# A change to a kernel

A Trainium2 kernel in Tile. Each change is traced through the code before it is run; then its result is given, and at the end why.

## The inputs

From the reference program:

~~~python
D_MODEL = 1024
BATCH = 1
SEQ = 512
DEPTH = 2
DEC_BATCH = 1
DEC_SEQ = 256
PAST_LEN = 128
N_MIXERS = 2
N_ATTN_LAYERS = (DEPTH + 1) // 2
N_CONV_LAYERS = DEPTH // 2
HEAD_DIM = 64
N_HEADS = D_MODEL // HEAD_DIM
N_KV_HEADS = N_HEADS // 4
Q_PER_KV = N_HEADS // N_KV_HEADS
WINDOW = 128
BLOCK = 128
N_BUCKETS = 32
MAX_DISTANCE = 128
CONV_WIDTH = 3
D_FF = 4 * D_MODEL
PLE_DIM = 256
EPS = 1e-6
NEG_INF = -1e30
kernel_name = "hybrid_swa_shortconv_encoder"
_drawn_inputs = setup_inputs
def setup_inputs(seed: int = 0) -> dict:
    key = jax.random.key(seed)
    ks = jax.random.split(key, 20)
    f32 = jnp.float32
    D = D_MODEL
    qkv_w = (N_HEADS + 2 * N_KV_HEADS) * HEAD_DIM
    def nrm(k, shape, scale):
        return jax.random.normal(k, shape, f32) * scale
    return {
        "x_prompt": nrm(ks[0], (BATCH, SEQ, D), 1.0),
        "x_sample": nrm(ks[1], (DEC_BATCH, DEC_SEQ, D), 1.0),
        "p_prompt": nrm(ks[2], (DEPTH, BATCH, SEQ, PLE_DIM), 1.0),
        "p_sample": nrm(ks[3], (DEPTH, DEC_BATCH, DEC_SEQ, PLE_DIM), 1.0),
        "rel_bias": nrm(ks[4], (N_BUCKETS, N_HEADS), 0.3),
        "attn_w_qkv": nrm(ks[5], (N_ATTN_LAYERS, D, qkv_w), D ** -0.5),
        "attn_w_o": nrm(ks[6], (N_ATTN_LAYERS, N_HEADS * HEAD_DIM, D), (N_HEADS * HEAD_DIM) ** -0.5),
        "attn_sink": nrm(ks[7], (N_ATTN_LAYERS, N_HEADS), 0.5),
        "conv_w_in": nrm(ks[8], (N_CONV_LAYERS, D, 3 * D), D ** -0.5),
        "conv_w": nrm(ks[9], (N_CONV_LAYERS, CONV_WIDTH, D), CONV_WIDTH ** -0.5),
        "conv_w_out": nrm(ks[10], (N_CONV_LAYERS, D, D), D ** -0.5),
        "mlp_w_up": nrm(ks[11], (DEPTH, D, D_FF), D ** -0.5),
        "mlp_w_down": nrm(ks[12], (DEPTH, D_FF, D), D_FF ** -0.5),
        "ple_w_gate": nrm(ks[13], (DEPTH, D, D), D ** -0.5),
        "ple_w_proj": nrm(ks[14], (DEPTH, PLE_DIM, D), PLE_DIM ** -0.5),
        "norm_mix": 1.0 + nrm(ks[15], (DEPTH, D), 0.05),
        "norm_mlp": 1.0 + nrm(ks[16], (DEPTH, D), 0.05),
        "norm_ple": 1.0 + nrm(ks[17], (DEPTH, D), 0.05),
        "final_norm": 1.0 + nrm(ks[18], (D,), 0.05),
    }
def setup_inputs(seed=0):
    import zlib
    import numpy as np
    out = dict(_drawn_inputs(seed))
    spreads = {}
    factors = {'attn_sink': 54.835, 'norm_ple': 6.243}
    for name, (base, spread) in spreads.items():
        noise = np.random.default_rng([zlib.crc32(name.encode()), seed]).standard_normal(out[name].shape)
        drawn = base * np.exp(spread * noise) if base else spread * noise
        out[name] = __import__('jax').numpy.asarray(drawn.astype(out[name].dtype))
    for name, factor in factors.items():
        out[name] = (out[name] * factor).astype(out[name].dtype)
    return out
~~~

## The kernel

This version passes the check below. Parts that the changes do not touch are left out, as marked.

~~~python
import itertools
from contextlib import ExitStack
import numpy as np
import concourse.bass as bass
import concourse.tile as tile
from concourse import mybir
from concourse._compat import with_exitstack
from concourse.masks import make_identity
F32 = mybir.dt.float32
F32R = mybir.dt.float32r
AF = mybir.ActivationFunctionType
ALU = mybir.AluOpType
PSUM = bass.MemoryType.PSUM
DRAM = bass.MemoryType.DRAM
P = 128
D = 1024
KB = D // P
SEQS = (512, 256)
T = sum(SEQS)
HEADS, KV, HD = 16, 4, 64
REP = HEADS // KV
FF = 4096
EPS = 1e-6
NEG = -1e30
CH = 1024
BM, BS, BO, BT, BL = 1, 3, 1, 2, 5
NA = 1
FG = 4
NG = FF // (FG * P)
H = T // 2
SKEW = 511
ROWS = 32
EXP_LN = "natural_log_exp_and_others"
BACC = dict(dynamic_dma_scratch_size=512)
@with_exitstack
def trunk_kernel(ctx: ExitStack, tc: tile.TileContext, a: dict, out: bass.AP):
    nc = tc.nc
    act, dve, pe = nc.scalar, nc.vector, nc.tensor
    const = ctx.enter_context(tc.tile_pool(name="const", bufs=1))
    main = ctx.enter_context(tc.tile_pool(name="main", bufs=1))
    slots = ctx.enter_context(tc.tile_pool(name="slots", bufs=1))
    wp = ctx.enter_context(tc.tile_pool(name="wp", bufs=2))
    stat = ctx.enter_context(tc.tile_pool(name="stat", bufs=1))
    dram = ctx.enter_context(tc.tile_pool(name="dram", bufs=1, space=DRAM))
    act.preload_act_table_set(EXP_LN)
    tmp, turn, shift = None, 0, 0
    vec = const.tile([P, 7 * KB + 3 * KB], F32, name="vec")
    def gain(i, m):
        return vec[:, i * KB + m : i * KB + m + 1]
    def tap(t, m):
        return vec[:, (7 + t) * KB + m : (7 + t) * KB + m + 1]
    sink = const.tile([P, HEADS], F32, name="sink")
    ident = const.tile([P, P], F32, name="ident")
    make_identity(nc, ident[:])
    ones32 = const.tile([P, P], F32, name="ones32")
    dve.memset(ones32[:], 1.0)
    ones = const.tile([P, P], F32R, name="ones")
    dve.tensor_copy(ones[:], ones32[:])
    eps = const.tile([P, 1], F32, name="eps")
    dve.memset(eps[:], EPS)
    def split(hi, lo, src):
        first = act.activation(hi, src, AF.Copy)
        dve.tensor_tensor(lo, src, hi.bitcast(F32), ALU.subtract)
        return first.ins
    def fetch(src):
        raw = wp.tile([P, CH], F32, name="wraw", bufs=3)
        nc.sync.dma_start(raw[:, : src.shape[1]], src)
        return raw
    def weight(src, n, raw=None, tag="w"):
        m = CH if src is None else src.shape[1]
        if raw is None:
            raw = fetch(src)
        pool, bufs = (wp, 2) if tag == "w" else (more, 1)
        hi, lo = (pool.tile([P, CH], F32R, tag=f"{tag}{p}", name=f"{tag}{p}", bufs=bufs) for p in ("hi", "lo"))
        split(hi[:, :m], lo[:, :m], raw[:, :m])
        return blocks(hi[:, :m], n), blocks(lo[:, :m], n)
    BANKS = {"A": 4, "C": 2, "B": 2}
    def bank(tag, name):
        return psum.tile([P, 512], F32, tag=tag, name=name, bufs=BANKS[tag])
    def fresh(name="mm", n=1, tag=None):
        nonlocal shift
        if tag is None:
            shift += 1
            tag = "ACAB"[shift % 4]
        return bank(tag, name) if n == 1 else [bank(tag, name) for _ in range(n)]
    def both(name="mm", tag=None):
        return [t[:, :H] for t in fresh(name, 2, tag)]
    def pieces(ps):
        return [(t, H * i, H * i + H) for i, t in enumerate(ps)]
    def group2(ps, terms, first=True, last=True):
        n = len(terms)
        for i, (wh, wl, xh, xl) in enumerate(terms):
            for j, (w, x) in enumerate(((wh, xh), (wh, xl), (wl, xh))):
                for t, o, e in pieces(ps):
                    pe.matmul(t, lhsT=w, rhs=x[:, o:e], start=first and i == 0 and j == 0, stop=last and i == n - 1 and j == 2)
    def group(ps, terms, tokens=T):
        n = len(terms)
        for i, (wh, wl, xh, xl) in enumerate(terms):
# ... lines 99 to 109 left out
    def slot(i, name, dt=F32R, n=T):
        return (slots if i < 32 else more).tile([P, n], dt, tag=f"S{i}", name=name)
    def big(name, dt=F32):
        nonlocal turn
        if more is None:
            return tmp.tile([P, T], dt, tag="t", name=name)
        turn += 1
        return tmp.tile([P, T], dt, tag=f"q{turn % 6}", name=name, bufs=1)
    def terms_of(w, xs, col=0):
        hi, lo = w
        c = slice(col, col + P)
        return [(wh[:, c], wl[:, c], xh, xl) for wh, wl, xh, xl in zip(hi, lo, *xs)]
    def blocks(t, n):
        m = t.shape[1] // n
        return [t[:, i * m : (i + 1) * m] for i in range(n)]
    class Norm:
        n = T
        def __init__(self, i, name, places, acc, rstd=None):
            self.i, self.name, self.places, self.rplace = i, name, places, rstd
            self.xs = [], []
            self.acc = slot(acc, f"acc_{name}", F32)[:, : self.n]
        def block(self, m, xb):
            g = gain(self.i, m)
            hi, lo = (slot(self.places[8 * p + m], f"xs_{self.name}") for p in range(2))
            self.xs[0].append(hi[:])
            self.xs[1].append(lo[:])
            act.activation(hi[:], xb, AF.Copy, scale=g)
            dve.scalar_tensor_tensor(lo[:], xb, g, hi[:].bitcast(F32), ALU.mult, ALU.subtract)
            self.square(m, xb)
        def square(self, m, xb):
            if m == 0:
                act.activation(self.acc, xb, AF.Square)
            else:
                sq = self.temp("sq")
                act.activation(sq, xb, AF.Square)
                dve.tensor_tensor(self.acc, self.acc, sq, ALU.add)
        def temp(self, name, dt=F32):
            if more is not None:
                return big(name, dt)[:, : self.n]
            return tmp.tile([P, T], dt, tag="n", name=name, bufs=3)[:, : self.n]
        aside = temp
        ready = False
        def acc_parts(self):
            ah, al = self.aside("ah", F32R), self.aside("al", F32R)
            self.last = split(ah, al, self.acc)
            return ah, al
        def table(self):
            if not self.ready:
                with tc.issue_after(self.last):
                    act.preload_act_table_set(EXP_LN)
            self.ready = True
        def sum_squares(self, psum, also=None, parts=None, tag=None):
# ... lines 162 to 168 left out
            if more is None:
                t = psum.tile([P, 1024], F32, tag="mm", name="ss")
# ... lines 171 to 177 left out
        def rstd(self, psum, ss=None):
            for step in self.rstd_steps(psum, ss):
                step()
            return self.r
        def rstd_steps(self, psum, ss=None):
# ... lines 183 to 186 left out
            def logs():
                self.table()
                for t, o, e in ss:
                    dve.tensor_scalar(v[:, o:e], t, 1.0 / D, EPS, ALU.mult, ALU.add)
                for t, o, e in ss:
                    act.activation(ln[:, o:e], t, AF.Ln, scale=1.0 / D, bias=eps[:])
                act.activation(y, ln, AF.Exp, scale=-0.5)
                act.activation(ln, y, AF.Square)
            def newton():
                dve.scalar_tensor_tensor(v, ln, -0.5, v, ALU.mult, ALU.mult)
            def result():
                if self.rplace is None:
                    self.r = stat.tile([P, n], F32, tag="rstd", name=f"rstd_{self.name}")[:]
                else:
                    self.r = slot(self.rplace, f"rstd_{self.name}", F32)[:, :n]
                dve.scalar_tensor_tensor(self.r, v, 1.5, y, ALU.add, ALU.mult)
            return [logs, newton, result]
    QS7 = {"w11": "x11", "s1": "t1", "s2": "t2", "w12": "x21", "s3": "t3", "s4": "x22", "w22": "t4"}
    class Norm7(Norm):
        def __init__(self, i, name, places, aside, acc, rstd=None, spare={}):
            super().__init__(i, name, places, acc, rstd)
            self.spare = spare
            self.free, self.x12 = list(places), list(aside)
            self.xs = {k: {} for k in (*QS7.values(), "x12")}
        def place(self):
            return slot(self.free.pop(0), "xs7")
        def aside(self, name, dt=F32):
            if name in self.spare:
                return slot(self.spare[name], name, dt)[:]
            return self.temp(name, dt)
# ... lines 217 to 231 left out
        def block(self, m, xb):
            self.plain_block(m, xb)
            self.square(m, xb)
        def combine(self, m):
            return self.copied(m, m + KB // 2).steps()
        def copied(self, *ms):
            self.q = getattr(self, "q", [])
            for m in ms:
                q = big("q")
                act.activation(q[:], x(m), AF.Copy, scale=gain(self.i, m))
                self.q.append(q)
            if len(self.q) == 2:
                (q1, q2), self.q = self.q, []
                return Sums(q1, q2, [self.free.pop(0) for _ in range(4)], self.xs, m % (KB // 2))
    class Sums:
        def __init__(self, q1, q2, places, xs, m):
            self.q1, self.q2, self.places, self.xs, self.m = q1, q2, places, xs, m
        def keep(self, t, names):
            for j, k in enumerate(names):
                self.xs[k][self.m] = tuple(p[:, j * H : j * H + H] for p in t)
        def t13(self):
            q1, q2 = self.q1, self.q2
            dve.tensor_tensor(q1[:, :H], q1[:, :H], q1[:, H:], ALU.subtract)
            dve.tensor_tensor(q1[:, H:], q2[:, H:], q1[:, H:], ALU.subtract)
        def t42(self):
            q1, q2 = self.q1, self.q2
            dve.scalar_tensor_tensor(q2[:, H:], q1[:, :H], -1.0, q2[:, H:], ALU.mult, ALU.subtract)
            dve.scalar_tensor_tensor(q2[:, :H], q2[:, H:], -1.0, q2[:, :H], ALU.mult, ALU.subtract)
        def high(self, i):
            t = [slot(self.places[2 * i + p], "t7") for p in range(2)]
            act.activation(t[0][:], (self.q1, self.q2)[i][:], AF.Copy)
            self.keep(t, (("t1", "t3"), ("t4", "t2"))[i])
            self.t = self.t + [t] if i else [t]
        def low(self, i):
            hi, lo = self.t[i]
            dve.tensor_tensor(lo[:], (self.q1, self.q2)[i][:], hi[:].bitcast(F32), ALU.subtract)
        def steps(self):
            return [
                self.t13,
                lambda: self.high(0),
                self.t42,
                lambda: self.high(1),
                lambda: self.low(0),
                lambda: self.low(1),
            ]
    class Acts(Sums):
        def highx(self, i):
            q = (self.q1, self.q2)[i]
            if i == 0:
                t = slot(self.places[4], "act")
                self.x1 = t[:, :H], t[:, H:]
                act.activation(t[:, :H], q[:, :H], AF.Copy)
                self.xs["x11"][self.m] = self.x1
            else:
                self.x2 = [slot(self.places[5 + p], "act") for p in range(2)]
                act.activation(self.x2[0][:], q[:], AF.Copy)
                self.keep(self.x2, ("x21", "x22"))
        def lowx(self, i):
            if i == 0:
                hi, lo = self.x1
                dve.tensor_tensor(lo, self.q1[:, :H], hi.bitcast(F32), ALU.subtract)
            else:
                hi, lo = self.x2
                dve.tensor_tensor(lo[:], self.q2[:], hi[:].bitcast(F32), ALU.subtract)
    class Weights7:
        def __init__(self, src1, src2, plain=False):
            self.plain = plain
            self.raw = [fetch(src1), fetch(src2)]
            self.w, self.parts, self.due = {}, {}, set()
            if not plain:
                self.s = [more.tile([P, CH], F32, tag=f"sum{i}", name="sum", bufs=1) for i in range(2)]
        def sums32(self):
            (r1, r2), a = self.raw, self.s[0]
            dve.tensor_tensor(a[:, :512], r1[:, :512], r2[:, :512], ALU.add)
            dve.tensor_tensor(a[:, 512:], a[:, :512], r2[:, 512:], ALU.add)
        def sums14(self):
            (r1, r2), (a, b) = self.raw, self.s
            dve.tensor_tensor(b[:, :512], r2[:, :512], r2[:, 512:], ALU.add)
            dve.tensor_tensor(b[:, 512:], r1[:, 512:], a[:, 512:], ALU.add)
        def high(self, group):
            self.due.add(group)
            names = self.GROUPS[group]
            if group in ("s32", "s14"):
                src = self.s[group == "s14"][:]
            else:
                src = self.raw[group != "direct"][:, CH - 512 * len(names) :]
            n = len(names) * 512
            if group == "s32" or (self.plain and group == "direct"):
                tag = "z"
            else:
                tag = "v" if group == "w22" else None
            if tag is None:
                hi, lo = (wp.tile([P, CH], F32R, name=f"w{p}", bufs=2) for p in ("hi", "lo"))
            else:
                hi, lo = (more.tile([P, n], F32R, tag=f"{tag}{p}", name=f"{tag}{p}", bufs=1) for p in ("hi", "lo"))
            act.activation(hi[:], src, AF.Copy)
            self.parts[group] = hi, lo, src
            for i, k in enumerate(names):
                c = slice(512 * i, 512 * i + 512)
                self.w[k] = hi[:, c], lo[:, c]
        def low(self, group):
            if group not in self.due:
                return
            self.due.remove(group)
            hi, lo, src = self.parts[group]
            dve.tensor_tensor(lo[:], src, hi[:].bitcast(F32), ALU.subtract)
        def split(self, group):
            self.high(group)
            self.low(group)
        GROUPS = {
            "direct": ("w11", "w12"),
            "second": ("w21", "w22"),
            "s32": ("s3", "s2"),
            "s14": ("s1", "s4"),
            "w22": ("w22",),
        }
    def product7(ps, w, key, xs, start, step=P, col=0):
        hi, lo = w.w[key]
        rhs = xs[QS7[key]]
        ks = [(slice(step * i + col, step * i + col + P), rhs[i]) for i in range(512 // step)]
        terms = [(hi[:, c], p) for c, ps_ in ks for p in ps_] + [(lo[:, c], ps_[0]) for c, ps_ in ks]
        for i, (a, b) in enumerate(terms):
            pe.matmul(ps, lhsT=a, rhs=b, start=start and i == 0, stop=i == len(terms) - 1, skip_group_check=True)
    pj = [dram.tile([KB, P, T], F32, name=f"pj{l}") for l in range(2)]
    def mixer_attention():
        s1, s2 = ExitStack(), ExitStack()
        psum = s2.enter_context(tc.tile_pool(name="psK", bufs=3, space=PSUM))
        nonlocal tmp
        ap = s1.enter_context(tc.tile_pool(name="attn", bufs=2))
        tmp = s1.enter_context(tc.tile_pool(name="tmpA", bufs=3))
        KHI, KLO, QS = (0, 1, 4, 8), (2, 3, 5, 9), (6, 7, 14, 15, 10, 11, 12, 13)
        khh, kll, qst = {}, {}, {}
        def pair(j, name, dt=F32):
            return main.tile([P, 2, T], dt, tag=f"x{j}", name=name)
        x = [pair(j, "x_in") for j in range(KB // 2)]
        def xin(m):
            return x[m // 2][:, m % 2, :]
        ET = mybir.EngineType
# ... lines 370 to 373 left out
        def products(terms):
            if not split_products:
                ps = psum.tile([P, 1024], F32, tag="mm", name="mm")
                group(ps, terms)
                yield ps[:, :T], 0, T
                return
            o = 0
            for i, n in enumerate(SEQS):
                ps = psum.tile([P, 512], F32, tag=f"mm{i}", name="mm", bufs=BM)
                group(ps, [(wh, wl, xh[:, o : o + n], xl[:, o : o + n]) for wh, wl, xh, xl in terms], n)
                yield ps[:, :n], o, o + n
                o += n
        def step(l, m, w, part, tag, vector):
            if tag == "L":
                t = ap.tile([P, T], F32, tag="L", name="pjs", bufs=BL)
            else:
                t = big("pjs")
            for ps, o, e in products(terms_of(w, part, col=m % 4 * P)):
                if vector:
                    dve.tensor_copy(t[:, o:e], ps)
                else:
                    act.activation(t[:, o:e], ps, AF.Copy)
            nc.sync.dma_start(pj[l][m], t[:])
        with tc.manual_schedule(engines=order):
            w0 = wp.tile([P, CH], F32, name="wraw", bufs=3)
# ... lines 399 to 410 left out
            rb = ap.tile([32, HEADS], F32, name="rb", bufs=1)
            nc.sync.dma_start(rb[:], a["rel_bias"][:])
            oh = ap.tile([32, 512], F32, tag="bias", name="oh", bufs=2)
            nc.sync.dma_start(oh[:], a["onehot"][:])
            mk = ap.tile([HEADS, 512], F32, tag="bias", name="mk", bufs=2)
            nc.sync.dma_start(mk[:], a["mask"][:].broadcast_to([HEADS, 512]))
            nc.sync.dma_start(sink[:], a["sink"][:].broadcast_to([P, HEADS]))
            hi = wp.tile([P, CH], F32R, name="whi", bufs=2)
            lo = wp.tile([P, CH], F32R, name="wlo", bufs=2)
# ... lines 420 to 435 left out
            bp = psum.tile([P, 512], F32, tag="S", name="bp", bufs=2)
            pe.matmul(bp[:HEADS, :], lhsT=rb[:], rhs=oh[:], start=True, stop=True)
            brow = tmp.tile([HEADS, 512], F32, tag="t", name="brow")
# ... lines 439 to 442 left out
        with s1:
            rawv = [fetch(a["w_v"][:, :T])]
            wq.append(fetch(a["w_q"][1]))
            skew = dram.tile([HEADS, (ROWS + 1) * SKEW], F32, name="skew")
# ... lines 447 to 484 left out
            rc = ap.tile([P, T // P], F32, name="rc", bufs=1)
            rt = psum.tile([P, 512], F32, tag="S", name="rt", bufs=2)
# ... lines 487 to 490 left out
            vv = ap.tile([P, T // P, KV, 2, HD], F32R, name="vv", bufs=1)
# ... lines 492 to 498 left out
            def values(n):
                ps = psum.tile([P, 512], F32, tag="S", name="vp", bufs=2)
                for k in range(KB):
                    xh, xl = (xs[i][k][:, n * P : (n + 1) * P] for i in range(2))
                    wh, wl = wv[0][k], wv[1][k]
                    pe.matmul(ps[:, :256], lhsT=xh, rhs=wh, start=k == 0, stop=False)
                    pe.matmul(ps[:, :256], lhsT=xh, rhs=wl, start=False, stop=False)
                    pe.matmul(ps[:, :256], lhsT=xl, rhs=wh, start=False, stop=k == KB - 1)
                src = ps[:, :256].rearrange("p (g d) -> p g d", g=KV)
                hi, lo = vv[:, n, :, 0, :], vv[:, n, :, 1, :]
                act.activation(hi, src, AF.Copy, scale=rc[:, n : n + 1])
                dve.scalar_tensor_tensor(lo, src, rc[:, n : n + 1], hi.bitcast(F32), ALU.mult, ALU.subtract)
# ... lines 511 to 515 left out
            psum = s1.enter_context(tc.tile_pool(name="psA", bufs=BM, space=PSUM))
# ... lines 517 to 520 left out
            def attend(g):
                heads[g] = pair(g, "heads")
                bias = []
                for hp in range(2):
                    b = ap.tile([P, 2, 384], F32, name="bias", bufs=2)
# ... lines 526 to 533 left out
                for s in SEQS:
                    hi_blk = lo_blk + s // P
                    for n in range(lo_blk, hi_blk):
# ... lines 537 to 540 left out
                        mx = ap.tile([P, REP], F32, name="mx")
                        lg = []
                        for hp in range(2):
                            L = ap.tile([P, 2, 384], F32, tag="L", name="L", bufs=BL)
                            for j in range(2):
                                h = REP * g + 2 * hp + j
                                S = psum.tile([P, 512], F32, tag="S", name="S", bufs=BS)
# ... lines 548 to 562 left out
                        nm = ap.tile([P, REP], F32, name="nm")
                        dve.tensor_scalar(nm[:], mx[:], -1.0, None, ALU.mult)
                        es = ap.tile([P, REP], F32, name="es")
                        dve.tensor_tensor(es[:], sink[:, hs], mx[:], ALU.subtract)
                        act.activation(es[:], es[:], AF.Exp)
                        sm = ap.tile([P, REP], F32, name="sm")
# ... lines 569 to 579 left out
                        O = psum.tile([P, 512], F32, tag="O", name="O", bufs=BO)
                        for b in range(nk):
                            pt = psum.tile([P, 512], F32, tag="PT", name="pt", bufs=BT)
# ... lines 583 to 589 left out
                            ph = ap.tile([P, 512], F32R, name="ph", bufs=2)
                            pl = ap.tile([P, 512], F32R, name="pl", bufs=2)
# ... lines 592 to 595 left out
                        ot = ap.tile([64, 512], F32, name="ot", bufs=1)
# ... lines 597 to 605 left out
            def split_heads(g):
                for i in range(2):
                    hi, lo = (slot(16 + 8 * p + 2 * g + i, "aos") for p in range(2))
                    split(hi[:], lo[:], heads[g][:, i, :])
                    aos[0].append(hi[:])
                    aos[1].append(lo[:])
            def output_part(m, w, col=0):
                for ps, o, e in products(terms_of(w, aos, col=col)):
                    dve.tensor_tensor(xa[m][:, o:e], xa[m][:, o:e], ps, ALU.add)
            def load_part(m0):
                for m in range(m0, m0 + 4):
                    xa[m] = slot(m, "xa", F32)
                    nc.sync.dma_start(xa[m][:], a["x"][m])
            def first_output():
                load_part(0)
                for j in range(2):
                    w = weight(a["w_o0"][j], 4)
                    for i in range(2):
                        output_part(2 * j + i, w, i * P)
            def second_output():
                split_heads(2)
                load_part(4)
                for m in range(4, KB):
                    output_part(m, weight(a["w_o1"][m - 4], 6))
            def keys1():
                keys(1, products(terms_of(weight(a["w_k"][1], KB), xs)))
            def projected():
                w = weight(a["proj"][1, 0], 2)
                for m in range(KB // 2):
                    step(1, m, w, part1, "t", False)
            part1 = [], []
            def inputs1():
                ps = [pair(2 + p, "p1", F32R) for p in range(2)]
                for k in range(2):
                    t = fetch(a["p"][1, :, k, :])
                    split(ps[0][:, k, :], ps[1][:, k, :], t[:, :T])
                    for p in range(2):
                        part1[p].append(ps[p][:, k, :])
            def begin_output():
                for g in range(2):
                    split_heads(g)
# ... lines 647 to 660 left out
    psum = ctx.enter_context(tc.tile_pool(name="ps", bufs=8, space=PSUM))
    more = ctx.enter_context(tc.tile_pool(name="more", bufs=1))
    tmp = ctx.enter_context(tc.tile_pool(name="tmpB", bufs=1))
    pairs = [main.tile([P, 2, T], F32, tag=f"x{j}", name="x") for j in range(KB // 2)]
    def x(m, o=0, n=T):
        return pairs[m // 2][:, m % 2, o : o + n]
    def add(m, ps, src=None):
        src = x(m) if src is None else src
        for t, o, e in pieces(ps):
            dve.tensor_tensor(x(m)[:, o:e], src[:, o:e], t, ALU.add)
    ET = mybir.EngineType
    PAIRED = [m + i for m in range(KB // 2) for i in (0, KB // 2)]
    def project_add(w, src, norm, first):
        def product(i, wt):
            ps = both()
            ts = terms_of(wt, src)
            group2(ps, [ts[k] for k in (*PAIRED[:6], *PAIRED[:5:-1])])
            return ps
        def weights(i):
            return weight(w[PAIRED[i]], KB)
        def block(i, ps):
            m = PAIRED[i]
            add(m, ps)
            norm.block(m, x(m))
# ... lines 685 to 729 left out
    def up_chunk(l, u):
        f = 4 * (u // 2) + u % 2
        return Weights7(a["up"][l, f], a["up"][l, f + 2], plain=u < PLAIN[l])
    PLAIN = 2, 2
    def weave(*chains):
        for steps in itertools.zip_longest(*chains):
            for step in steps:
                if step:
                    step()
    def second_inputs(places):
        part = [], []
        ws = []
        def behind(i):
            if i < 2:
                raw = fetch(a["p"][1, :, i, :])
                hi, lo = (slot(places[2 * i + p], "p1") for p in range(2))
                split(hi[:], lo[:], raw[:, :T])
                part[0].append(hi[:])
                part[1].append(lo[:])
            elif i == 3:
                ws.append(weight(a["proj"][1, 1], 2))
            elif i == 5:
                ws.append(up_chunk(0, 0))
        def product(m):
            ps = both("pj", "ABCA"[m])
            group2(ps, terms_of(ws[0], part, col=m * P))
            return ps
# ... lines 757 to 761 left out
        def output(m):
            ps = both()
            if m < KB // 2:
                group2(ps, terms_of(w[m], [p[4:] for p in aos], col=m % 2 * P))
            else:
                group2(ps, terms_of(w2, [p[6:] for p in aos], col=(m - 4) * P))
            return ps
# ... lines 769 to 776 left out
    def first_tail(norm, places, output, product, ws):
        pjs = []
        def copied(m):
            t = slot(places[m], "pjs", F32)
            for f, o, e in pieces(pjs[m]):
                act.activation(t[:, o:e], f, AF.Copy)
            nc.sync.dma_start(pj[1][KB // 2 + m], t[:])
        norm.ready = True
        c = ws[1]
        m6, m7 = PAIRED[6:]
        ps = [output(m) for m in (m6, m7)]
        pjs.extend(product(m) for m in range(KB // 2))
        add(m6, ps[0], xa[m6])
        norm.plain_block(m6, x(m6))
        norm.square(m6, x(m6))
        c.high("direct")
        add(m7, ps[1], xa[m7])
        norm.plain_block(m7, x(m7))
        c.low("direct")
        norm.square(m7, x(m7))
        copied(0)
        parts = norm.acc_parts()
        s0 = norm.copied(0, 4)
        copied(1)
        s0.t13()
        c.high("second")
        s0.high(0)
        c.low("second")
        copied(2)
        s0.t42()
        s0.high(1)
        s1 = norm.copied(1, 5)
        copied(3)
        s0.low(0)
        s0.low(1)
        return c, up_chunk(0, 1), parts, s1
    def mlp(l, norm, nxt, w, places, early, product=None, begun=None):
        xs = norm.xs
        r = parts = None
        todo = list(range(early, KB // 2))
        groups = [{k: {} for k in QS7.values()} for _ in range(NG)]
        pend = []
        def rectified(t, src, o, e, op):
            dve.scalar_tensor_tensor(t[:, o:e], src, 0.0, r[:, o:e], op, ALU.mult)
        def squared(t):
            act.activation(t[:], t[:], AF.Square)
        def acts_of(u, y1, y2, rest):
            own = places[7 * (u % 2) : 7 * (u % 2) + 7]
            e = Acts(y1, y2, own, groups[u // 2], u % 2)
            if u < 2 * NG - 2:
                return [
                    lambda: squared(rest),
                    lambda: e.highx(0),
                    lambda: (e.highx(1), e.lowx(0), e.lowx(1), e.t13()),
                    e.t42,
                    lambda: e.high(0),
                    lambda: e.high(1),
                    lambda: e.low(0),
                    lambda: e.low(1),
                ]
            def whole(i, q):
                hi, lo = slot(own[2 * i], "act"), slot(own[2 * i + 1], "act")
                split(hi[:], lo[:], q[:])
                groups[u // 2].setdefault("whole", {})[u % 2, i] = hi[:], lo[:]
            return [lambda: squared(rest), lambda: whole(1, y2), lambda: whole(0, y1)]
        def late(n=1):
            for _ in range(n):
                if pend:
                    pend.pop(0)()
        def plain_block(ps, i, w, ks=range(KB)):
            for k in ks:
# ... lines 848 to 850 left out
                for j, (wt, part) in enumerate(((hi, 0), (hi, 1), (lo, 0))):
                    for o in range(2):
                        pe.matmul(
                            ps[o],
                            lhsT=wt[:, c],
                            rhs=xs[f"x{h + 1}{1 + o}"][m][part],
                            start=k == 0 and j == 0,
                            stop=k == KB - 1 and j == 2,
                        )
        def up_begun(u, w, make, then):
            nonlocal r
            v, parts, *sums = begun
            ps = [both(f"p{i + 1}", "A") for i in range(2)]
            if sums:
# ... lines 865 to 868 left out
            logs()
            v.split("direct")
            newton()
            result()
            r = norm.r
            y = [big(f"y{i + 1}") for i in range(2)]
            for i in range(2):
                if i:
# ... lines 877 to 879 left out
                if i == 0:
                    squared(y[0])
            pend.extend(acts_of(u, *y, y[1]))
            return v
        def up_first(ps, w, v, parts, s1):
# ... lines 885 to 887 left out
            plain_block(ps[0], 0, w, range(4, KB))
            plain_block(ps[1], 1, w)
            logs, newton, result = norm.rstd_steps(psum, ss)
            logs()
            s1.t13()
            s1.t42()
            s1.high(0)
            s1.high(1)
            newton()
            s2 = norm.copied(2, 6)
            result()
            r = norm.r
            s1.low(0)
            s1.low(1)
            v.high("direct")
            s2.t13()
            s2.high(0)
            v.low("direct")
            s2.t42()
            s2.high(1)
            s3 = norm.copied(3, 7)
            s2.low(0)
            s2.low(1)
            y = [big(f"y{i + 1}") for i in range(2)]
            for i in range(2):
                for o in range(2):
                    rectified(y[i], ps[i][o], H * o, H * o + H, ALU.max)
                if i == 0:
                    s3.t13()
                    s3.high(0)
                    squared(y[0])
                    s3.t42()
                    s3.high(1)
                    v.high("second")
                    s3.low(0)
                    s3.low(1)
                    v.low("second")
            pend.extend(acts_of(0, *y, y[1]))
            return v
        def up_plain(u, w, make, then):
            nonlocal r, parts
            ps = [both(f"p{i + 1}", {0: "AA", 1: "BC"}.get(u, "AA")[i]) for i in range(2)]
            known = r is not None
            y1 = y2 = None
            def rects(*which):
                for i, o in which:
                    rectified((y1, y2)[i], ps[i][o], H * o, H * o + H, ALU.max)
            order = [(i, ks, (0, 1)) for i in range(2) for ks in ((0, 6), (6, 8))]
            if known or parts:
                order = [(i, (0, 8), (o,)) for i in range(2) for o in (1, 0)]
            for n, (i, ks, sides) in enumerate(order):
                for k in range(*ks):
                    m, h = PAIRED[k] % (KB // 2), PAIRED[k] // (KB // 2)
                    c = slice(P * m, P * m + P)
                    hi, lo = w.w[f"w{i + 1}{h + 1}"]
                    for j, (wt, part) in enumerate(((hi, 0), (hi, 1), (lo, 0))):
                        for o in sides:
                            pe.matmul(
                                ps[i][o],
                                lhsT=wt[:, c],
                                rhs=xs[f"x{h + 1}{1 + o}"][m][part],
                                start=k == 0 and j == 0,
                                stop=k == KB - 1 and j == 2,
                            )
                if n == 0:
                    v = make()
                    if not known and not parts:
                        parts = norm.acc_parts()
                        norm.table()
                    rest, pend[:] = pend[:4], pend[4:]
                    split2 = [lambda: v.split("second")] if v.plain else []
                    soon = v.plain and len(todo) and product
                    weave(split2 + [lambda: v.split("direct")] if soon else [])
                    weave(rest, norm.combine(todo.pop(0)) if todo else [], [] if soon else split2)
                    if product and not known:
                        ss = norm.sum_squares(psum, parts=parts, tag="C")
                elif n == 1:
                    if not product and not known:
                        ss = norm.sum_squares(psum, parts=parts, tag="C")
                    if v.plain and not soon:
                        v.split("direct")
                    steps = [] if known else norm.rstd_steps(psum, ss)
                    for step in steps[:1]:
                        step()
                    sums = [] if v.plain else [v.sums32, v.sums14, lambda: v.split("direct")]
                    weave(norm.combine(todo.pop(0)) if todo else [], sums, pend)
                    pend.clear()
                    for step in steps[1:]:
                        step()
                    r = norm.r
                elif n == 2:
                    if not v.plain:
                        v.split("s32")
                    y1, y2 = big("y1"), big("y2")
                    rects((0, 1), (0, 0))
                    squared(y1)
                else:
                    rects((1, 1), (1, 0))
                    pend.extend(acts_of(u, y1, y2, y2))
            return v
        def up(u, w, make, then):
            first = u == PLAIN[l]
            w.low("s32")
            w.split("s14")
            if not first:
                late()
            v = make()
            seven = isinstance(v, Weights7)
            a = bank("A", "a")[:, :H]
            product7(a, w, "w11", xs, True)
            if not first:
                late()
            c = bank("A" if first else "C", "c")[:, :H]
            act.activation(c, a, AF.Copy)
            late(3 if first else 1)
            w.split("w22")
            late()
            b = bank("A" if first else "B", "b")[:, :H]
            product7(b, w, "s3", xs, True)
            p = big("p")[:, :H]
            act.activation(p, b, AF.Copy)
            if seven:
                v.sums32()
            product7(a, w, "s2", xs, False)
            d = bank("B", "d")[:, :H]
            act.activation(d, a, AF.Copy)
            late(2)
            if seven:
                v.sums14()
                v.high("s32")
            late()
            product7(c, w, "w12", xs, False)
            if seven:
                v.high("direct")
            product7(a, w, "s1", xs, False)
            y1, y2 = big("y1"), big("y2")
            dve.tensor_tensor(y2[:, H:], a, p, ALU.add)
            rectified(y1, c, 0, H, ALU.max)
            late()
            if seven:
                v.low("direct")
            else:
                v = [then(0)]
            product7(d, w, "w22", xs, False)
            dve.tensor_tensor(y2[:, :H], d, p, ALU.add)
            rectified(y2, y2[:], 0, T, ALU.min)
            squared(y2)
            product7(a, w, "s4", xs, False)
            rectified(y1, a, H, T, ALU.max)
            pend.extend(acts_of(u, y1, y2, y1))
            return v
        def down(g, h, w, make, then):
            xg = groups[g]
            top, low = ([x(4 * h + 2 * i + s) for s in range(2)] for i in range(2))
            def products(ts, key, start):
                for s, t in enumerate(ts):
                    product7(t, w, key, xg, start, 2 * P, s * P)
            def copies(tag, src):
                out = [bank(tag, tag)[:, :H] for _ in range(2)]
                for t, f in zip(out, src):
                    act.activation(t, f, AF.Copy)
                return out
            def added(dst, o, src, op):
                for t, f in zip(dst, src):
                    dve.tensor_tensor(t[:, o : o + H], t[:, o : o + H], f, op)
            w.low("s32")
            w.split("s14")
            if h == 0:
                late()
            v = make()
            a = [bank("A", "a")[:, :H] for _ in range(2)]
            products(a, "w11", True)
            c = copies("C", a)
            w.split("w22")
            v.sums32()
            b = [bank("B", "b")[:, :H] for _ in range(2)]
            products(b, "s3", True)
            p = big("p")
            for i in range(2):
                act.activation(p[:, i * H : i * H + H], b[i], AF.Copy)
            products(a, "s2", False)
            d = copies("B", a)
# ... lines 1070 to 1109 left out
        with tc.manual_schedule(engines={ET.Activation, ET.PE, ET.DVE}):
            for i, (job, *args) in enumerate(jobs):
                def make():
                    if i + 1 == len(jobs):
                        return None
                    what, *n = jobs[i + 1]
                    if what is not down:
                        return up_chunk(l, *n)
                    k = (KB // 2) * n[0] + 2 * n[1]
                    return Weights7(a_down[k], a_down[k + 1])
# ... lines 1120 to 1122 left out
    def gate(w, xs, o, n):
        ts = terms_of(w, [[t[:, o : o + n] for t in p] for p in xs])
        if n == T:
            gp = both("gate")
            group2(gp, ts)
            return pieces(gp)
        gp = fresh("gate")
        group(gp, ts, n)
        return [(gp[:, :n], 0, n)]
    def gated(l, m, gp, r, o, n, nxt, places):
        pr = places(m) if callable(places) else slot(places[m % 3], "pr", F32)
        nc.sync.dma_start(pr[:, :n], pj[l][m, :, o : o + n])
        t = big("gt")
        for ps, i, e in gp:
            dve.tensor_tensor(t[:, i:e], ps, r[:, o + i : o + e], ALU.mult)
        nxt.gated = act.activation(t[:, :n], t[:, :n], AF.Sigmoid).ins
        dve.tensor_tensor(t[:, :n], pr[:, :n], t[:, :n], ALU.mult)
        xb = x(m, o, n)
        dve.tensor_tensor(xb, xb, t[:, :n], ALU.add)
        return xb
    def ple(norm, nxt):
        def place(m):
            return more.tile([P, CH], F32, tag=("sum0", "sum1", "zhi")[PAIRED.index(m) % 3], name="pr", bufs=1)
        def product(m, w):
            return gate(w, norm.xs, 0, T)
        def weights(i):
            return weight(a["gate"][0, PAIRED[i]], KB)
        def steps(i, gp):
            m = PAIRED[i]
            pr = place(m)
            nc.sync.dma_start(pr[:, :T], pj[0][m])
            t = big("gt")
            def times():
                for ps, o, e in gp:
                    dve.tensor_tensor(t[:, o:e], ps, r[:, o:e], ALU.mult)
            def sigmoid():
                nxt.gated = act.activation(t[:], t[:], AF.Sigmoid).ins
            def added():
                dve.tensor_tensor(t[:], pr[:, :T], t[:], ALU.mult)
                dve.tensor_tensor(x(m), x(m), t[:], ALU.add)
# ... lines 1163 to 1224 left out
    def last_ple(norm, full, rest, prs, ys, finals):
# ... lines 1226 to 1239 left out
        first, second = Last(0, s0, *finals[0]), Last(s0, s1, *finals[1])
        def product(fin, m):
            return gate(ws[m], norm.xs, fin.o, fin.n)
        def block(fin, m, gp=None):
            return gated(1, m, gp or product(fin, m), r, fin.o, fin.n, fin, prs)
# ... lines 1245 to 1249 left out
        held = [slot(i, "y", F32)[:, : n * s1].rearrange("p (m n) -> p m n", m=n) for i, (_, n) in zip(ys, groups)]
        y = {m + i: t[:, i, :] for t, (m, n) in zip(held, groups) for i in range(n)}
        outs = [more.tile([P, CH], F32, tag=tag, name="o", bufs=1) for tag in ("sum0", "sum1", "zhi", "zlo")]
        left = list(range(KB))
        adds = []
        def gate_of(m):
            [(ps, _, _)] = product(second, m)
            pr = slot(prs[m % 3], "pr", F32)
            nc.sync.dma_start(pr[:, :s1], pj[1][m, :, s0:])
            t = big("gt")
            dve.tensor_tensor(t[:, :s1], ps, r[:, s0:], ALU.mult)
            second.gated = act.activation(t[:, :s1], t[:, :s1], AF.Sigmoid).ins
            return t, pr
        def added(m, t, pr):
            dve.tensor_tensor(t[:, :s1], pr[:, :s1], t[:, :s1], ALU.mult)
            dve.tensor_tensor(x(m, s0, s1), x(m, s0, s1), t[:, :s1], ALU.add)
        def squared(m):
            if m == 0:
                return act.activation(second.acc, x(m, s0, s1), AF.Square)
            sq = second.temp("sq")
            act.activation(sq, x(m, s0, s1), AF.Square)
            adds.append(lambda: dve.tensor_tensor(second.acc, second.acc, sq, ALU.add))
        def stored(n):
            for _ in range(n):
                i = left.pop(0)
                o = outs[i // 2][:, i % 2 * s0 : i % 2 * s0 + s0]
                dve.scalar_tensor_tensor(o, x(i, 0, s0), gain(6, i), rf, ALU.mult, ALU.mult)
                nc.sync.dma_start(out[i, :, :s0], o)
        ET = mybir.EngineType
# ... lines 1279 to 1318 left out
    def conv_weights(kind, p, plain=False):
        f = (KB, 2 * KB, 0)[kind] + p
        return Weights7(a["w_in"][f], a["w_in"][f + KB // 2], plain)
    def mixer_conv(norm, w, v, norm_parts, held, finals, places, nxt):
        xs = norm.xs
        s0, s1 = SEQS
        Z = T + 3
# ... lines 1326 to 1331 left out
        pend, after, kept, done = [], [], {}, {}
        ys = [None] * KB, [None] * KB
        parts_of = iter(places)
        def late(n=1):
            for _ in range(n):
                if pend:
                    pend.pop(0)()
        def split_out(m):
            hi, lo = (slot(next(parts_of), "ys") for _ in range(2))
            split(hi[:], lo[:], done.pop(m)[:])
            ys[0][m], ys[1][m] = hi[:], lo[:]
        def taps(i, p):
            m, n = p + i * (KB // 2), T + 1
            yr = []
            def second(t):
                dve.scalar_tensor_tensor(y[i][:, :n], z[i][:, t : t + n], tap(t, m), y[i][:, :n], ALU.mult, ALU.add)
            def times():
                yr.append(big("yr"))
                kept["yr", i] = yr[0]
                dve.tensor_tensor(yr[0][:, :s0], y[i][:, :s0], norm.r[:, :s0], ALU.mult)
# ... lines 1352 to 1358 left out
        def zpart(i, src, o, e, at=0):
            k = 1 + (o >= s0)
            dve.tensor_tensor(z[i][:, o + k : e + k], kept["c", i][:, o:e], src[:, o - at : e - at], ALU.mult)
# ... lines 1362 to 1377 left out
        def low(kind, p, ps, q, o):
            if o:
                kept["low"] = big("low")
            t = kept["low"]
            dve.tensor_tensor(t[:, o : o + H], ps, q, ALU.add)
            if o:
                return
            if kind == 0:
                kept["c", 1] = t
                dve.tensor_tensor(t[:], t[:], r2[:], ALU.mult)
            elif kind == 1:
                zpart(1, t, 0, s0)
                zpart(1, t, s0, T)
                after.extend(taps(1, p))
            else:
                f = big("b2") if p == KB // 2 - 1 else slot(finals.pop(0), "b", F32)
                done[p + KB // 2] = f
                after.append(
                    lambda: dve.scalar_tensor_tensor(f[:], t[:], -1.0, kept["yr", 1][:], ALU.mult, ALU.mult)
                )
        def plain(w):
# ... lines 1399 to 1414 left out
            def squares():
                act.activation(r2[:], norm.r, AF.Square)
                first(0)
            def first(i):
                kept["c", i] = big(f"c{i + 1}")
                for o in range(2):
                    c = slice(H * o, H * o + H)
                    dve.scalar_tensor_tensor(
                        kept["c", i][:, c], ps[i][o], 1.0 - 2 * i, r2[:, c], ALU.mult, ALU.mult
                    )
            pend.extend([logs, newton, result, squares, lambda: first(1)])
        a_out = a["w_out"]
        def seven(kind, p, w, make, first, last):
            busy = kind == 2
            w.low("s32")
# ... lines 1430 to 1473 left out
        ET = mybir.EngineType
        with tc.manual_schedule(engines={ET.Activation, ET.PE, ET.DVE}):
            for i, (kind, p) in enumerate(jobs):
                def make():
                    return conv_weights(*jobs[i + 1]) if i + 1 < len(jobs) else None
                if i == 0:
# ... lines 1480 to 1488 left out
        def __init__(self, o, n, acc, rstd):
            self.o, self.n = o, n
            super().__init__(6, f"final{o}", (), acc, rstd)
# ... lines 1492 to 1496 left out
    held = old[8:13]
    finals = old[13:] + rest[20:23]
    parts = [rest[23], xs0[16], rest[24], finals[0], finals[1], xs3[0], xs3[7], finals[2]]
# ... lines 1500 to 1523 left out
def _t5_onehot():
    steps = np.array([1, 2, 3, 4, 5, 6, 7, 8, 12, 16, 23, 32, 46, 64, 91])
    rel = np.arange(512) - 255
    n = np.abs(rel)
    bucket = np.where(rel > 0, 16, 0) + (n[:, None] >= steps[None, :]).sum(1)
    inside = n <= 128
    onehot = np.zeros((32, 512), np.float32)
    onehot[bucket[inside], np.nonzero(inside)[0]] = 1.0
    mask = np.where(inside, 0.0, NEG).astype(np.float32)[None, :]
    return onehot, mask
# ... lines 1534 to 1536 left out
    def cols(w):
        k, m = w.shape
        return c(w.reshape(k // P, P, m // P, P).transpose(2, 1, 0, 3).reshape(m // P, P, k))
    def rows(w, n, step):
        k, m = w.shape
        g = k // (n * P)
        return c(
            w.reshape(g, n, P, m // step, step).transpose(0, 3, 2, 1, 4).reshape(g * (m // step), P, n * step)
        )
# ... lines 1546 to 1574 left out
def kernel(**inputs):
# ... lines 1576 to 1579 left out
    for name, v in _layout(inputs).items():
        arrays[f"in_{name}"] = v
        args[name] = nc.dram_tensor(f"in_{name}", v.shape, mybir.dt.from_np(v.dtype), kind="ExternalInput").ap()
    out = nc.dram_tensor("out", (KB, P, T), F32, kind="ExternalOutput").ap()
# ... lines 1584 to 1590 left out
~~~

## The check

Each version is built for the chip and then run in the instruction-level simulator with its race detector on. The run must end, and the outputs must be finite and agree with the reference within bounds. A version can fail by a data race, a semaphore race, a deadlock, NaN or inf, wrong values, a read of memory that it has not written, or a refusal by the build. The simulator fills memory that was never written with NaN and refuses most reads of bytes that still belong to an earlier tile. Tile gives a tile its slot at its first write; tiles of one tag take their slots in the order in which the code first writes them, while other ready work may be reordered; a deadlock over slots is found when the kernel is built. The race detector takes semaphore waits and drains, with what follows from them, as order. Queue order serves between TensorE's matmuls and transposes, except in the row-tile case below; on another engine it does not order a compute instruction's write after an earlier compute instruction's read, whatever the distance. It also counts as data races, when nothing orders them, two engines on one PSUM bank and 32-partition quadrant, reads included; two matmuls from different row tiles of one tiling mode into one bank and quadrant; and two Pool instructions in which different Q7 cores both read or both write the same 16 partitions, the cores being counted from each operand's start partition. A wait on an engine's compute instruction covers its earlier compute instructions. Most reads of SBUF or PSUM bytes last written under another tensor's name are refused, padding included.

## Change 1, to the kernel above

~~~diff
--- before.py
+++ after.py
@@ -297,6 +297,7 @@
         def __init__(self, src1, src2, plain=False):
             self.plain = plain
             self.raw = [fetch(src1), fetch(src2)]
+            self.src = src1, src2
             self.w, self.parts, self.due = {}, {}, set()
             if not plain:
                 self.s = [more.tile([P, CH], F32, tag=f"sum{i}", name="sum", bufs=1) for i in range(2)]
@@ -329,6 +330,12 @@
             for i, k in enumerate(names):
                 c = slice(512 * i, 512 * i + 512)
                 self.w[k] = hi[:, c], lo[:, c]
+        def added(self, group):
+            self.high(group)
+            self.due.remove(group)
+            hi, lo, _ = self.parts[group]
+            act.activation(lo[:], hi[:].bitcast(F32), AF.Copy, scale=-1.0)
+            nc.gpsimd.dma_start(lo[:], self.src[group == "second"], accum_op=ALU.add)
         def low(self, group):
             if group not in self.due:
                 return
@@ -799,9 +806,8 @@
         s0 = norm.copied(0, 4)
         copied(1)
         s0.t13()
-        c.high("second")
+        c.added("second")
         s0.high(0)
-        c.low("second")
         copied(2)
         s0.t42()
         s0.high(1)
@@ -897,12 +903,11 @@
             s2 = norm.copied(2, 6)
             result()
             r = norm.r
+            v.added("direct")
             s1.low(0)
             s1.low(1)
-            v.high("direct")
             s2.t13()
             s2.high(0)
-            v.low("direct")
             s2.t42()
             s2.high(1)
             s3 = norm.copied(3, 7)
@@ -918,10 +923,9 @@
                     squared(y[0])
                     s3.t42()
                     s3.high(1)
-                    v.high("second")
+                    v.added("second")
                     s3.low(0)
                     s3.low(1)
-                    v.low("second")
             pend.extend(acts_of(0, *y, y[1]))
             return v
         def up_plain(u, w, make, then):
@@ -949,7 +953,29 @@
                                 start=k == 0 and j == 0,
                                 stop=k == KB - 1 and j == 2,
                             )
-                if n == 0:
+                if begun and n == 0:
+                    v = make()
+                elif begun and n == 1:
+                    steps, pend[:] = pend[:], []
+                    steps[0]()
+                    v.sums32()
+                    steps[1]()
+                    steps[2]()
+                    v.split("direct")
+                    steps[3]()
+                    steps[4]()
+                    v.split("s32")
+                    y1, y2 = big("y1"), big("y2")
+                    rects((0, 1), (0, 0))
+                    steps[5]()
+                    v.sums14()
+                    squared(y1)
+                elif begun and n == 2:
+                    rects((1, 1))
+                elif begun:
+                    rects((1, 0))
+                    pend.extend(steps[6:] + acts_of(u, y1, y2, y2))
+                elif n == 0:
                     v = make()
                     if not known and not parts:
                         parts = norm.acc_parts()
@@ -999,7 +1025,7 @@
                 late()
             c = bank("A" if first else "C", "c")[:, :H]
             act.activation(c, a, AF.Copy)
-            late(3 if first else 1)
+            late(5 if first else 1)
             w.split("w22")
             late()
             b = bank("A" if first else "B", "b")[:, :H]
~~~

### Trace

1. Hunks in order.
- `self.src = src1, src2`: keeps the two DRAM access patterns, no device effect.
- New `added(group)`: ACT writes `hi`, ACT writes `lo` as `-hi`, and a Pool-queue DMA adds DRAM data into `lo`. It touches tags `whi`/`wlo` or `zhi`/`zlo`.
- `first_tail`: `c.added("second")` replaces `high` and `low`.
- `up_first`: `v.added("direct")` moves ahead of `s1.low`, and `v.added("second")` replaces the second pair.
- `up_plain`: four `begun` branches reorder `pend`, sums, splits, rects. They touch tags `z`, `whi`, `sum0`, `sum1`, `q*` and banks A.
- `up`: `late(3 if first...)` becomes `late(5 if first...)`.

2. Does `added` compute the same residual? `low` gave `src - hi`. Now `act.activation(lo[:], hi[:].bitcast(F32), AF.Copy, scale=-1.0)` gives `-hi`, and the DMA adds the source. Negating an already rounded value loses nothing, so the rounded sum is the same residual. The source index is 0 for "direct" and 1 for "second", as in `self.raw[group != "direct"]`. With two names the raw slice starts at `1024 - 1024 = 0`, so it covers the whole [128, 1024] block, which is also the extent of `self.src[...]`. Both groups passed have two names, and `hi`, `lo` are 1024 wide in either tag.

3. Is the DMA legal? The source is F32 and the destination is F32R. The Trainium skill's DMA page says a float32r destination always casts, and that cast and accumulate each need the GpSimd queue. The line is `nc.gpsimd.dma_start`, so both conditions hold. Whether the two may be combined the Trainium skill does not say directly; its rules row sends both to GpSimd. The destination is SBUF, not PSUM.

4. Do the descriptors fit? `BACC = dict(dynamic_dma_scratch_size=512)` is small. The DMA page counts 9 read and 9 write descriptors per engine for a 128-partition transfer with one run per partition. Here each row is one 4096-byte run. At 16 bytes each, nine take 144 bytes. If an engine's ring is one partition line of 512 bytes, it holds 32. Three such DMAs exist, spread in time. This leaves room under that reading, though the ring layout is not fully stated.

5. Is there a race on `lo`? The accumulate reads and writes `lo` after ACT wrote it, and PE reads it afterwards. The DMA page warns that nothing holds the bytes during an accumulate. The only earlier access to this tile is the ACT write, which shares all bytes with the DMA's destination, so Tile's write-after-write dependency makes Pool wait on it. The matmuls read `lo` through `self.w[k] = hi[:, c], lo[:, c]`, a tracked read after the DMA write. No second DMA targets that tile. In each changed place `due.remove(group)` turns later `low` calls into no-ops.

6. Can `v.added("direct")` overwrite weights in use? Chunk 1 is plain, so direct takes tag `z`, bufs 1, which chunk 0's direct held. Chunk 0's direct serves `i = 0` (`w11`, `w12`). The blocks for `ps[0]` and `ps[1]` are both issued before the call, and neither depends on it. ACT waits for PE and PE does not wait for ACT's new tile, so there is no cycle. "second" takes one of two `wp` slots, in the same first-write order as before.

7. The `begun` path by hand, u = 1. `r` is set by the begun first chunk, so `known` is true and `order` is (0, side 1), (0, side 0), (1, side 1), (1, side 0). At n = 0 only `make()` runs. At n = 1 both sides of product 0 are finished and `rects((0, 1), (0, 0))` reads them. At n = 2 `rects((1, 1))` passes one pair, and at n = 3 `rects((1, 0))` reads the last. Each bank is read after its stop matmul.

8. `pend` enters with 8 entries from `acts_of(0, ...)`. Indices 0 to 5 run once each in order: squared, highx0, the highx1 group with t13, t42, high0, high1. `steps[6:]` keeps low0 and low1, then eight more are appended, making 10. In `up(2)`, `first` skips the initial late. The old count of 3 consumed the new entries 0 to 2; five now consume low0, low1 and the same three. Hence the constant change agrees.

9. Is `z` overwritten early by the moved `v.split("s32")`? It was at n = 2 and is now at n = 1. Chunk 1's direct weights in `z` serve only i = 0, whose matmuls are orders 0 and 1. The remaining orders use `w21`, `w22` in `wp`. The move is safe. `v.split("direct")` of chunk 2 takes the other `wp` slot, whose earlier owner was chunk 0's second, last read in u = 0.

10. Sums: `sums32` fills both halves of `s[0]` before `split("s32")`; `sums14` reads `a[:, 512:]` and writes `s[1]` before `up` calls `w.split("s14")`. `w.low("s32")` finds the group already removed. Nothing is read unwritten.

11. `big` rotation over six tags: u = 0 takes k, k+1; u = 1 takes k+2, k+3; `p` is k+4; the next `y1`, `y2` are k+5 and k again. The deferred low0 and low1 read k and k+1 inside `late(5)`, before `p` is even made. This slot reuse therefore stays in order, and no engine meets its own future.

12. Could `begun` drop `norm.combine(todo.pop(0))`? The new branches pop nothing. On the sums path, `first_tail` does `norm.copied(0, 4)` and starts (1, 5), and `up_first` adds (2, 6) and (3, 7), so all four are made. For the begun case without sums, the early value and lines 877-879 are left out, as are the calls of `mlp`; no verdict can rest there.

13. Weighing: values, slot reuse and step counts agree on the printed path. The riskiest new access is the accumulating cast DMA into `lo`, ordered by the ACT write of the same tile and placed on GpSimd. Residual doubt lies in builder acceptance of accumulate into F32R with a 512-byte scratch, and in the hidden `todo` of a begun layer. The forecast is a pass.

Verdict before the run: it passes the check (chance of passing: 72 in 100).

### Result

The version passed the check. It also gave the right result on a Trainium2 chip.

## Why change 1 passed

A near version deadlocked:

~~~text
DeadlockException: Deadlock detected!
Tile wraw_4613 (needed by I-4614, InstDMACopy from kernel.py::67) is waiting for a slot of tag 'wraw' (without tag= or offset=, a tile's tag is its name) of pool 'wp' (bufs=3); all of that tag's slots are held by wraw_4465, wraw_4467, wraw_4611.
Tile y2_4572 (needed by I-4573, InstTensorTensor from kernel.py::1050) is waiting for a slot of tag 'q2' of pool 'tmpB' (bufs=1); all of that tag's slots are held by y1_4152.
If the tiles on a line above must be live at the same time, raise bufs= for their tag or give some of them another tag.
  line 1610, in kernel: with tile.TileContext(nc) as tc:
~~~

From that version to this one:

~~~diff
--- before.py
+++ after.py
@@ -1026,5 +1026,5 @@
             c = bank("A" if first else "C", "c")[:, :H]
             act.activation(c, a, AF.Copy)
-            late(3 if first else 1)
+            late(5 if first else 1)
             w.split("w22")
             late()
~~~

The risk is the backlog in `pend`. The new last branch of `up_plain` does `pend.extend(steps[6:] + acts_of(u, y1, y2, y2))`: two old entries plus eight new. In the first `up`, `late(5 if first else 1)` and the later calls pop 5 + 1 + 2 + 1 + 1 = 10, so only the chunk's own eight remain. With 3 they pop 8. The calls of `late` in each later printed `up` also sum to 8, 7 of them before `y2` is first written, so while each chunk adds eight entries the `up` jobs alone do not take the two extra entries; how many a `down` pops is partly left out.

The message shows a `y2` waiting for 'q2', held by a `y1`. In `big`, six calls share the rotation, so this holder is six calls back. The last reader of a `y1` is `low(0)`: seventh of eight entries, but ninth of ten. If it is still in `pend` when `y2` is first written, it stands behind that write in program order, and the slot is never freed. The wraw line is likely the next weights queued behind the same stall.

Likely the pair lies across two `down` jobs between two `up` jobs, if each `down` makes one `big`. The job list and part of `down` are left out. The deciding rule, that a slot is freed only after its readers, comes from the message and the code.

The trace in hindsight. The forecast was right. Step 8 decided it: 2 + 8 = 10 entries, and the five pops take the two old ones plus the same three as before. Step 1's "banks A" is false: for u = 1 `up_plain` picks the tags from "BC", so the `begun` branches read banks of B and C; nothing later in the trace rests on it. Step 11 followed only the first reuse, where u = 0's `low0` would also run under a count of 3, so it does not explain the near version's wait; the carried backlog was not followed into later jobs. Step 7's "`r` is set by the begun first chunk" rests partly on left-out lines of `up_first`; step 4's ring layout was a guess. The pass settles the doubts about accumulate into F32R and the 512-byte scratch for this build, and the chip run gave the right result.

To carry over. When a change carries extra deferred steps into a queue drained by fixed counts, count the pops job by job, past the first one, and check that each tile's last deferred reader is issued before its rotating tag is first written again.
